# A change to a kernel

A Trainium2 kernel in raw Bass. Each change is traced through the code before it is run; then its result is given, and at the end why.

## The inputs

From the reference program:

~~~python
D_MODEL = 2048
BATCH = 1
SEQ = 256
DEPTH = 2
EXPAND = 2
W_MIX = EXPAND * D_MODEL
W_CONV = W_MIX // 2
CONV_GROUPS = 16
CONV_WIDTH = 3
N_RET_HEADS = 8
W_RET = W_MIX - W_CONV
RET_DV = W_RET // N_RET_HEADS
RET_DK = RET_DV // 2
W_QK = N_RET_HEADS * RET_DK
RET_CHUNK = 128
ROPE_THETA = 10000.0
NORM_EPS = 1e-6
W_IN_SPLITS = (W_CONV, W_CONV, W_CONV, W_CONV, W_QK, W_QK, W_RET, W_RET)
W_IN_TOTAL = sum(W_IN_SPLITS)
kernel_name = "hybrid_shortconv_retention_parallel_heads"
_drawn_inputs = setup_inputs
def setup_inputs(seed: int = 0) -> dict:
    key = jax.random.key(seed)
    ks = jax.random.split(key, 12)
    f32 = jnp.float32
    x = jax.random.normal(ks[0], (BATCH, SEQ, D_MODEL), f32)
    c = jax.random.normal(ks[1], (BATCH, D_MODEL), f32)
    offset = jax.random.randint(ks[2], (BATCH, 1), 0, 1024, dtype=jnp.int32)
    positions = jnp.arange(SEQ, dtype=jnp.int32)[None, :] + offset
    norm_pre = 1.0 + 0.05 * jax.random.normal(ks[3], (DEPTH, D_MODEL), f32)
    norm_post = 1.0 + 0.05 * jax.random.normal(ks[4], (DEPTH, D_MODEL), f32)
    w_ada = 0.1 * D_MODEL ** -0.5 * jax.random.normal(ks[5], (DEPTH, D_MODEL, 3 * D_MODEL), f32)
    b_ada = 0.01 * jax.random.normal(ks[6], (DEPTH, 3 * D_MODEL), f32)
    w_in = D_MODEL ** -0.5 * jax.random.normal(ks[7], (DEPTH, D_MODEL, W_IN_TOTAL), f32)
    conv_w = CONV_WIDTH ** -0.5 * jax.random.normal(ks[8], (DEPTH, CONV_WIDTH, W_CONV), f32)
    gn_gain = 1.0 + 0.05 * jax.random.normal(ks[9], (DEPTH, W_RET), f32)
    w_out = W_MIX ** -0.5 * jax.random.normal(ks[10], (DEPTH, W_MIX, D_MODEL), f32)
    return {"x": x, "c": c, "positions": positions, "norm_pre": norm_pre, "norm_post": norm_post,
            "w_ada": w_ada, "b_ada": b_ada, "w_in": w_in, "conv_w": conv_w,
            "gn_gain": gn_gain, "w_out": w_out}
def setup_inputs(seed=0):
    import zlib
    import numpy as np
    out = dict(_drawn_inputs(seed))
    spreads = {}
    factors = {'norm_pre': 6.423, 'norm_post': 8.0, 'b_ada': 3.971, 'gn_gain': 200.0}
    for name, (base, spread) in spreads.items():
        noise = np.random.default_rng([zlib.crc32(name.encode()), seed]).standard_normal(out[name].shape)
        drawn = base * np.exp(spread * noise) if base else spread * noise
        out[name] = __import__('jax').numpy.asarray(drawn.astype(out[name].dtype))
    for name, factor in factors.items():
        out[name] = (out[name] * factor).astype(out[name].dtype)
    return out
~~~

## The kernel

This version passes the check below. Parts that the changes do not touch are left out, as marked.

~~~python
import math
from contextlib import ExitStack
import numpy as np
import concourse.bass as bass
from concourse import mybir
F32 = mybir.dt.float32
F32R = mybir.dt.float32r
I32 = mybir.dt.int32
ALU = mybir.AluOpType
ACT = mybir.ActivationFunctionType
P = 128
D = 2048
S = 256
LAYERS = 2
KT = D // P
NT = S // P
W_CONV = 2048
HEADS = 8
DK, DV = 128, 256
W_QK = HEADS * DK
CONV_K = 3
EPS = 1e-6
COL_GB, COL_GC, COL_U, COL_G = 0, W_CONV, 2 * W_CONV, 3 * W_CONV
COL_Q = 4 * W_CONV
COL_V = COL_Q + 2 * W_QK
COL_GR = COL_V + HEADS * DV
BLK = 512
TILES = BLK // P
CK = 4
GROUPS = KT // CK
SLOTS = 4
QK, VV, GC, UU, GB, GG, GR = range(7)
BLOCKS = 7
TURNS = 4
CH_TURN = BLOCKS * GROUPS
CH_OUT = (2 * D // (CK * P)) * (D // BLK)
OUT_CH = 2 * D // (CK * P)
CH_LAYER = TURNS * CH_TURN + CH_OUT
POOL_G = 3
LEAD = 4
COL = 32
ADA_START = 8
ADA_TURN = (3, 1)
Z_TURN = 26
Z_OUT = D // P
Z_LAYER = TURNS * Z_TURN + Z_OUT
LO_TURN = 24
LO_LAYER = TURNS * LO_TURN + Z_OUT
PRM_B, PRM_PRE, PRM_POST, PRM_GN, PRM_C, PRM_CW = 0, 96, 128, 160, 192, 208
PRM = 304
def ada_before(layer):
    n = ADA_TURN[layer] * GROUPS
    at = [0] * (CH_TURN + LEAD)
    for i in range(n):
        at[LEAD + 1 + (i * (CH_TURN - LEAD)) // n] += 1
    return at
def mod_points(layer):
    return (GC, GB, GR) if layer == 0 else (GR,)
def build(nc, x, c, positions, norm_pre, norm_post, w_ada, b_ada, w_in, conv_w, gn_gain, w_out,
          consts, decay, out):
    ctx = ExitStack()
    with ctx:
        def sb(name, shape, dt=F32):
            return ctx.enter_context(nc.sbuf_tensor(name, shape, dt))
        def sem(name):
            return ctx.enter_context(nc.semaphore(name))
        xT = sb("xT", [P, KT, S])
        H = sb("H", [P, KT, 2 * S], F32R)
        Y2 = sb("Y2", [P, KT, 2 * S], F32R)
        yr = sb("yr", [P, KT, S])
        stage = sb("stage", [P, SLOTS, CK, BLK])
        w_hi = sb("w_hi", [P, 4, 2, BLK], F32R)
        w_lo = sb("w_lo", [P, 4, 2, BLK], F32R)
        bufA = sb("bufA", [P, 4, S])
        bufB = sb("bufB", [P, 4, S])
        bufC = sb("bufC", [P, 4, S])
        cu = sb("cu", [P, 4, S + 2])
# ... lines 78 to 87 left out
        ident = sb("ident", [P, P + 2])
        ones = sb("ones", [P, P])
# ... lines 90 to 94 left out
        ga = sb("ga", [P, KT])
        gp = sb("gp", [P, KT])
        stats = sb("stats", [P, 4, 6])
        mv = sb("mv", [P, 4, 2])
        rs4 = sb("rs4", [P, 4])
        nb4 = sb("nb4", [P, 4])
        warm = sb("warm", [P, 1])
        mhalf = sb("mhalf", [P, 4])
        var_t, rt, tmp_t = (cu[:, t, 2:S + 2] for t in range(3))
        Z = [ctx.enter_context(nc.psum_tensor(f"Z{t}", [P, 2 * S], F32)) for t in range(4)]
        SC = [ctx.enter_context(nc.psum_tensor(f"SC{t}", [P, 2 * S], F32)) for t in range(2)]
        IN = [ctx.enter_context(nc.psum_tensor(f"IN{t}", [P, 2 * S], F32)) for t in range(2)]
        s_par = sem("params_loaded")
        s_x = sem("x_loaded")
        s_pos = sem("positions_loaded")
# ... lines 110 to 142 left out
        s_o = sem("o_squared")
        s_gp = sem("gate_gain_done")
        s_ou = sem("o_gated")
        s_osum = sem("o_summed")
        s_xn = sem("x_new")
        s_xp = sem("x_new_last_group")
        s_rt = sem("o_rstd_done")
        s_xsq = sem("x_squared")
        s_xsum = sem("x_summed")
        s_var = sem("variance_done")
        s_adapart = sem("ada_chunk_multiplied")
        s_sqrt = sem("sqrt_done")
        s_hf = sem("h_done")
        s_h = sem("h_split")
        s_tp = sem("start_transposes")
        s_tpc = sem("start_copied")
        s_cs = sem("c_silu_done")
        s_tab = sem("angle_done")
# ... lines 161 to 164 left out
        s_oc = [sem("out_copied_v"), sem("out_copied_s")]
        s_out = sem("out_stored")
        s_vd = sem("vector_step")
# ... lines 168 to 171 left out
        def hold(eng, name):
            eng.sem_inc(s_held[name], 1)
        class Steps:
            def __init__(self, eng, s):
                self.eng, self.s, self.n, self.turn, self.per = eng, s, 0, None, 0
            def then(self, ins):
                ins.then_inc(self.s, 1)
                self.n += 1
                self.last = self.n if self.turn is None else self.n + self.turn * self.per
            def wait(self):
                self.eng.wait_ge(self.s, self.last)
            def loop(self, turn, per):
                self.turn, self.per, self.at = turn, per, self.n
            def end(self, turns):
                assert self.n - self.at == self.per, (self.n - self.at, self.per)
                self.n += self.per * (turns - 1)
                self.turn = None
        def stage_pos(layer, j, w):
            base = ADA_START * GROUPS
            for earlier in range(layer):
                base += TURNS * (CH_TURN + ADA_TURN[earlier] * GROUPS) + CH_OUT
            return base + w + sum(ada_before(layer)[:w + 1]) + j * (CH_TURN + ADA_TURN[layer] * GROUPS)
        def out_pos(layer, nb, w):
            return stage_pos(layer, TURNS, 0) + OUT_CH * nb + w
        def ck(layer, j, w):
            return CH_LAYER * layer + w + j * CH_TURN
        def ck_out(layer, nb, w):
            return CH_LAYER * layer + TURNS * CH_TURN + w + nb * OUT_CH
        def z_at(layer, j, b):
            return 4 + Z_LAYER * layer + 4 * b - (2 if b > VV else 0) + j * Z_TURN
        def zlo_at(layer, j, b):
            return LO_LAYER * layer + 4 * b - (4 if b > VV else 0) + j * LO_TURN
        def z_out(layer, nb):
            return 4 + Z_LAYER * layer + TURNS * Z_TURN + nb * 4
        def zlo_out(layer, nb):
            return LO_LAYER * layer + TURNS * LO_TURN + nb * 4
        def ada_no(layer, j, m):
            return ADA_START + (TURNS * ADA_TURN[0] if layer else 0) + m + j * ADA_TURN[layer]
        def ada_bank(b):
            return SC[1] if b == GC else IN[1]
        ADA_WHAT = (((0, 2), (1, 1), (1, 0)), ((1, 2),))
        @block.sync
        def _(sp):
            def load(slot, pos, dst, src, first=False):
                if not first:
                    sp.wait_ge(s_used, pos - SLOTS + 1)
                    hold(sp, "sp")
                sp.dma_start(dst, src).then_inc(s_stage[slot], 16)
            def rows(w, kc):
                return w[kc * CK * P:(kc + 1) * CK * P, :].rearrange("(a p) n -> p a n", p=P)
            sp.dma_start(ident[:, :], consts).then_inc(s_par, 16)
            pr = yr[:, :, :].rearrange("p t s -> p (t s)")
            for l in range(LAYERS):
# ... lines 225 to 230 left out
                sp.dma_start(bufA[48 * l:48 * l + 48, 2, 0:P],
                             conv_w[l, :, :].rearrange("k (r q) -> (k r) q", q=P)).then_inc(s_par, 16)
            sp.dma_start(bufA[96:112, 1, 0:P], c[0, :].rearrange("(r q) -> r q", q=P)).then_inc(s_par, 16)
            pos = 0
            for g in range(GROUPS):
# ... lines 236 to 287 left out
            for g in range(GROUPS):
                for i in range(NT):
                    sp.wait_ge(s_oc[i], g + 1)
                    sp.dma_start(out[0, i * P:(i + 1) * P, g * BLK:(g + 1) * BLK],
                                 stage[:, i, g, :]).then_inc(s_out, 16)
            sp.wait_ge(s_out, 16 * GROUPS * NT)
        @block.scalar
        def _(act):
            def split(slot, value, w, n, block=GROUPS):
                parity = w % 2
                act.wait_ge(s_stage[slot], value)
                for h in range(2):
                    act.wait_ge(s_pe, 4 * n + (4 if h or w % block == 1 else 2))
                    nc.scalar.copy(w_hi[:, 2 * parity + h, :, :],
                                   stage[:, slot, 2 * h:2 * h + 2, :]).then_inc(s_hi, 1)
            def z_low(pe, t, zlo, z):
                act.wait_ge(s_pe, pe)
                act.wait_ge(s_z, z)
                nc.scalar.copy(lo_sb[:, t % 2, :], Z[t][:, S:2 * S]).then_inc(s_zlo, 1)
            def ada_hi(k):
                act.wait_ge(s_acc, k + 1)
                act.wait_ge(s_mm, k)
                nc.scalar.copy(acc_hi[:, :], acc[:, :]).then_inc(s_ahi, 1)
            def sqrt(k):
                act.wait_ge(s_var, k)
                nc.scalar.activation(rt, var_t, ACT.Sqrt).then_inc(s_sqrt, 1)
            def x_squares(base, k):
                for g in range(GROUPS):
                    if k and g == POOL_G:
                        act.wait_ge(s_xp, k)
                    else:
                        act.wait_ge(s_xn, base + g + 1)
                    if g >= 2:
                        act.wait_ge(s_xsum, KT * k + 4 * (g - 1))
                    nc.scalar.activation((bufA, bufB)[g % 2][:, :, :], xT[:, 4 * g:4 * g + 4, :],
                                         ACT.Square).then_inc(s_xsq, 1)
            def h_hi(g, n):
                act.wait_ge(s_hf, n)
                nc.scalar.copy(H[:, 4 * g:4 * g + 4, 0:S], (bufA, bufB)[g % 2][:, :, :]).then_inc(s_yhi, 1)
            act.dma_start(bufC[:, 0, :].bitcast(I32),
                          positions.rearrange("a s -> (a s)").partition_broadcast(P)).then_inc(s_pos, 16)
# ... lines 329 to 331 left out
            for g in range(GROUPS):
                for i in range(2):
                    act.wait_ge(s_tp, 3 + 2 * g + i + 1)
                    nc.scalar.copy(xT[:, 4 * g + 2 * i:4 * g + 2 * i + 2, :],
                                   (SC, IN)[g % 2][i][:, :].rearrange("p (t s) -> p t s", t=2)).then_inc(s_xc, 1)
            act.wait_ge(s_xc, 2 * GROUPS)
            act.sem_inc(s_xn, GROUPS)
            def first_split(l, w):
                p = stage_pos(l, 0, w)
                act.wait_ge(s_k[w], 16 * ((TURNS + 1) * l + 1))
                split(p % SLOTS, 16 * (p // SLOTS + 1), w, ck(l, 0, w))
            x_squares(0, 0)
            ada_hi(0)
            ada_hi(1)
            sqrt(1)
            h_hi(0, 1)
            act.wait_ge(s_tab, 1)
            nc.scalar.activation(sin_t[:, :], bufC[:, 1, :], ACT.Sin).then_inc(s_sin, 1)
            nc.scalar.activation(cos_t[:, :], bufC[:, 1, :], ACT.Sin, scale=0.5).then_inc(s_sin, 1)
            for g in range(1, GROUPS):
                ada_hi(2 * g)
# ... lines 353 to 356 left out
            for l in range(LAYERS):
# ... lines 358 to 404 left out
                def out_block(nb, first=False, last=False):
                    for w in range(LEAD if first else 1, OUT_CH + (0 if last else 1)):
                        pos = out_pos(l, 0, w)
                        split(w % SLOTS, nb * (16 * OUT_CH // SLOTS) + 16 * (pos // SLOTS + 1), w,
                              ck_out(l, nb, w), OUT_CH)
                        if first and w < LEAD + GROUPS:
                            if w == LEAD:
                                act.wait_ge(s_pe, 8 + 4 * ck_out(l, 0, 0))
                                act.wait_ge(s_yr, 4 + 4 * TURNS * (l + 1))
                            q = 4 * (w - LEAD)
                            nc.scalar.copy(H[:, q:q + 4, 0:S], yr[:, q:q + 4, :]).then_inc(s_yhi, 1)
                    if not last:
                        out_z(nb, first)
                def out_z(nb, first=False):
                    for t in range(TILES):
                        z_low(8 + 4 * ck_out(l, nb, OUT_CH - 1) + t + 1, t, 0, z_out(l, nb) + max(0, t - 1))
                    if not first or l:
                        act.wait_ge(s_osum, KT * l + 4 * nb)
                    for t in range(TILES):
                        act.wait_ge(s_z, z_out(l, nb) + t + 1)
                        nc.scalar.activation(bufA[:, t, :], yr[:, bass.ds(nb * 4 + t, 1), :].rearrange("p o s -> p (o s)"),
                                             ACT.Square).then_inc(s_o, 1)
                    act.wait_ge(s_gp, l + 1)
                    act.wait_ge(s_o, KT * l + nb * 4 + 4)
                    for t in range(TILES):
                        o = yr[:, bass.ds(nb * 4 + t, 1), :].rearrange("p o s -> p (o s)")
                        nc.scalar.activation(o, o, ACT.Copy, scale=gp[:, bass.ds(nb * 4 + t, 1)]).then_inc(s_ou, 1)
                out_block(0, first=True)
                with act.Fori(1, 3) as nb:
                    out_block(nb)
                out_block(3, last=True)
                nc.scalar.activation(warm[:, :], ones[:, 0:1], ACT.Sqrt)
                if l < LAYERS - 1:
                    first_split(l + 1, 0)
                    out_z(3)
                    first_split(l + 1, 1)
                else:
                    out_z(3)
                sqrt(2 * l + 2)
                if l < LAYERS - 1:
                    x_squares(GROUPS + POOL_G * l, l + 1)
                    sqrt(2 * l + 3)
            for g in range(GROUPS):
                act.wait_ge(s_ot, 2 * g + 2)
                nc.scalar.copy(stage[:, 1, g, :], (SC, IN)[g % 2][1][:, :]).then_inc(s_oc[1], 1)
        @block.vector
        def _(dve):
            me = Steps(dve, s_vd)
            V = nc.vector
            def split(slot, parity, n, rest=None):
                for h in range(2):
                    dve.wait_ge(s_hi, 2 * n + h + 1)
                    ins = V.tensor_tensor(w_lo[:, 2 * parity + h, :, :], stage[:, slot, 2 * h:2 * h + 2, :],
                                          w_hi[:, 2 * parity + h, :, :].bitcast(F32), ALU.subtract)
                    ins.then_inc(s_lo, 1)
                if rest:
                    rest()
                dve.wait_ge(s_lo, 2 * n + 2)
                used(2 if rest else 1)
            def ada_chunk(slot, value, kc, first, part):
                if part[0] == 0:
                    dve.wait_ge(s_stage[slot], value)
                for a in part:
# ... lines 468 to 471 left out
                    else:
                        me.wait()
                        ins = V.scalar_tensor_tensor(acc[:, :], w, c_silu[:, k:k + 1], acc[:, :],
                                                     ALU.mult, ALU.add)
                    me.then(ins)
                me.wait()
            def ada_low(k):
                dve.wait_ge(s_ahi, k + 1)
                V.tensor_tensor(acc_lo[:, :], acc[:, :], acc_hi[:, :].bitcast(F32), ALU.subtract).then_inc(s_alo, 1)
            def used(count=1):
                dve.sem_inc(s_used, count)
            def mods(k, col, bank):
                dve.wait_ge(s_mm, k + 1)
                V.tensor_tensor(mod[:, bass.ds(col, 4)], ada_bank(bank)[:, 0:8:2], prm[:, bass.ds(col, 4)], ALU.add)\
                    .then_inc(s_mod, 1)
            def z_out_of(t, zlo, dst):
                dve.wait_ge(s_zlo, zlo)
                V.tensor_tensor(dst, Z[t][:, 0:S], lo_sb[:, t % 2, :], ALU.add).then_inc(s_z, 1)
            def variance(sources, start=True):
                for i, src in enumerate(sources):
                    if i == 0 and start:
                        ins = V.tensor_scalar(var_t, src, 1.0 / D, EPS, ALU.mult, ALU.add)
                    else:
                        me.wait()
                        ins = V.scalar_tensor_tensor(var_t, src, 1.0 / D, var_t, ALU.mult, ALU.add)
                    me.then(ins)
                me.wait()
            def rstd(k):
                dve.sem_inc(s_var, 1)
                dve.wait_ge(s_sqrt, k)
                me.then(V.reciprocal(rt, rt))
                me.wait()
                me.then(V.scalar_tensor_tensor(tmp_t, rt, -0.5, rt, ALU.mult, ALU.mult))
                me.wait()
                me.then(V.tensor_tensor(tmp_t, tmp_t, var_t, ALU.mult))
                me.wait()
                me.then(V.scalar_tensor_tensor(rt, tmp_t, 1.5, rt, ALU.add, ALU.mult))
                me.wait()
            def rt4():
                return rt.rearrange("p (o s) -> p o s", o=1).broadcast_to([P, 4, S])
            def h_group(l, g, n):
                buf = (bufA, bufB)[g % 2]
                me.then(V.scalar_tensor_tensor(ga[:, 4 * g:4 * g + 4], mod[:, 48 * l + KT + 4 * g:48 * l + KT + 4 * g + 4],
                                               1.0, prm[:, PRM_PRE + KT * l + 4 * g:PRM_PRE + KT * l + 4 * g + 4],
                                               ALU.add, ALU.mult))
                me.then(V.tensor_tensor(buf[:, :, :], xT[:, 4 * g:4 * g + 4, :], rt4(), ALU.mult))
                me.wait()
                for t in range(4):
                    k = 4 * g + t
                    ins = V.tensor_scalar(buf[:, t, :], buf[:, t, :], ga[:, k:k + 1],
                                          mod[:, 48 * l + k:48 * l + k + 1], ALU.mult, ALU.add)
                    me.then(ins)
                me.wait()
                dve.sem_inc(s_hf, 1)
                dve.wait_ge(s_yhi, n)
                V.tensor_tensor(H[:, 4 * g:4 * g + 4, S:2 * S], buf[:, :, :],
                                H[:, 4 * g:4 * g + 4, 0:S].bitcast(F32), ALU.subtract).then_inc(s_h, 1)
            V.memset(ones[:, :], 1.0).then_inc(s_tpc, 1)
            me.then(V.memset(cu[:, :, 0:2], 0.0))
            me.then(V.memset(ones_r[:, :].bitcast(F32), 1.0))
            dve.sem_inc(s_used, ADA_START * GROUPS)
            me.then(V.memset(c_cols[:, :, :], 0.0))
            me.wait()
            dve.sem_inc(s_tpc, 1)
            dve.sem_inc(s_z, 4)
# ... lines 537 to 545 left out
            for k in range(ADA_START):
                g, part = k // 2, 1 - k % 2
                dve.wait_ge(s_adapart, GROUPS * (k + 1))
                V.tensor_copy(acc[:, :], Z[2 + k % 2][:, :]).then_inc(s_acc, 1)
                ada_low(k)
                mods(k, KT * part + 4 * g, 1)
                if k == 1:
                    dve.wait_ge(s_xsum, KT)
                    variance([SC[0][:, 0:S]])
                    rstd(1)
                if k == ADA_START - 1:
                    split(stage_pos(0, 0, 0) % SLOTS, 0, ck(0, 0, 0))
                if part == 0:
                    dve.wait_ge(s_mod, k + 1)
                    h_group(0, g, g + 1)
            for l in range(LAYERS):
# ... lines 562 to 566 left out
                with dve.Fori(0, TURNS) as j:
                    me.loop(j, PER_TURN[l])
                    seen = 0
                    for w in range(LEAD, CH_TURN + LEAD):
# ... lines 571 to 620 left out
                        for k in (k for k in range(CONV_K) if CONV_STEPS[k] == (b, late)):
# ... lines 622 to 633 left out
                            if k < CONV_K - 1:
                                me.wait()
                            else:
                                ins.then_inc(s_cv, 1)
                        if (b, late) == (GG, 2):
                            dve.wait_ge(s_sg, TURNS * l + 1 + j)
                            dve.wait_ge(s_cg, TURNS * l + 1 + j)
                            V.tensor_tensor(bufC[:, :, :], bufC[:, :, :], bufA[:, :, :], ALU.mult).then_inc(s_y, 1)
                        if b in mod_points(l) and late == 1:
                            m = mod_points(l).index(b)
# ... lines 644 to 646 left out
                def out_block(nb, first=False, last=False):
                    for w in range(LEAD if first else 1, OUT_CH + (0 if last and l == LAYERS - 1 else 1)):
                        split(w % SLOTS, w % 2, ck_out(l, nb, w))
                        if first and w < LEAD + GROUPS:
                            q = 4 * (w - LEAD)
                            dve.wait_ge(s_yhi, yhi0 + TURNS + w - LEAD + 1)
                            V.tensor_tensor(H[:, q:q + 4, S:2 * S], yr[:, q:q + 4, :],
                                            H[:, q:q + 4, 0:S].bitcast(F32), ALU.subtract).then_inc(s_hr, 1)
                        if last and w == OUT_CH - 2:
                            dve.wait_ge(s_osum, KT * l + 12)
                            variance([IN[0][:, 0:S], IN[0][:, S:2 * S], IN[1][:, 0:S]])
                    for t in range(TILES):
                        z_out_of(t, zlo_out(l, nb) + t + 1,
                                 yr[:, bass.ds(nb * 4 + t, 1), :].rearrange("p o s -> p (o s)"))
                dve.wait_ge(s_mod, ada_no(l, TURNS, 0))
                V.tensor_tensor(gp[:, :], mod[:, 48 * l + 2 * KT:48 * l + 3 * KT],
                                prm[:, PRM_POST + KT * l:PRM_POST + KT * l + KT], ALU.mult).then_inc(s_gp, 1)
                dve.wait_ge(s_yr, 4 + 4 * TURNS * (l + 1))
                out_block(0, first=True)
                with dve.Fori(1, 3) as nb:
                    out_block(nb)
                out_block(3, last=True)
                dve.wait_ge(s_osum, KT * (l + 1))
                variance([IN[1][:, S:2 * S]], start=False)
                rstd(2 * l + 2)
                dve.sem_inc(s_rt, 1)
                for g in range(POOL_G):
                    dve.wait_ge(s_ou, KT * l + 4 * g + 4)
                    me.then(V.tensor_tensor(yr[:, 4 * g:4 * g + 4, :], yr[:, 4 * g:4 * g + 4, :], rt4(), ALU.mult))
                    me.wait()
                    V.tensor_tensor(xT[:, 4 * g:4 * g + 4, :], yr[:, 4 * g:4 * g + 4, :], xT[:, 4 * g:4 * g + 4, :],
                                    ALU.add).then_inc(s_xn, 1)
                if l < LAYERS - 1:
                    split(stage_pos(l + 1, 0, 1) % SLOTS, 1, ck(l + 1, 0, 1))
                    dve.wait_ge(s_xsum, KT * (l + 2))
                    variance([SC[0][:, 0:S]])
                    rstd(2 * l + 3)
                    for g in range(GROUPS):
                        h_group(l + 1, g, yhi0 + TURNS + GROUPS + g + 1)
            for g in range(GROUPS):
                dve.wait_ge(s_ot, 2 * g + 1)
                V.tensor_copy(stage[:, 0, g, :], (SC, IN)[g % 2][0][:, :]).then_inc(s_oc[0], 1)
        @block.gpsimd
        def _(pool):
            me = Steps(pool, s_pd)
            G = nc.gpsimd
            def step(ins):
                me.then(ins)
                me.wait()
            step(G.memset(mhalf[:, :], -0.5))
            ang, u, n = bufC[:, 1, :], bufC[:, 2, :], bufC[:, 3, :]
            pool.wait_ge(s_pos, 16)
            pool.wait_ge(s_par, 16 * 12)
            step(G.tensor_copy(u, bufC[:, 0, :].bitcast(I32)))
            step(G.tensor_scalar(ang, u, ident[:, P:P + 1], None, ALU.mult))
            turn = 2 * math.pi
# ... lines 703 to 711 left out
                    step(G.tensor_scalar(u, n, part * scale, None, ALU.mult))
                    step(G.tensor_tensor(ang, ang, u, ALU.subtract))
            edge = float(np.nextafter(np.float32(math.pi), np.float32(0)))
            step(G.tensor_scalar(ang, ang, edge, None, ALU.min))
            step(G.tensor_scalar(ang, ang, -edge, None, ALU.max))
            pool.sem_inc(s_tab, 1)
            pool.wait_ge(s_sin, 2)
            step(G.tensor_tensor(cos_t[:, :], cos_t[:, :], cos_t[:, :], ALU.mult))
            step(G.tensor_scalar(cos_t[:, :], cos_t[:, :], -2.0, 1.0, ALU.mult, ALU.add))
            step(G.tensor_scalar(sin_t[:, :], sin_t[:, :], ident[:, P + 1:P + 2], None, ALU.mult))
            def all4(t):
                return t[:, :].rearrange("p (o s) -> p o s", o=1).broadcast_to([P, 4, S])
            for l in range(LAYERS):
                with pool.Fori(0, TURNS) as j:
                    me.loop(j, 5)
                    pool.wait_ge(s_z, z_at(l, j, VV))
                    me.then(G.tensor_tensor(bufC[:, :, :], bufA[:, :, :], all4(cos_t), ALU.mult))
                    pool.wait_ge(s_swap, 2 * TURNS * l + 2 + 2 * j)
                    me.then(G.tensor_tensor(bufB[:, :, :], bufB[:, :, :], all4(sin_t), ALU.mult))
                    me.wait()
                    G.tensor_tensor(bufC[:, :, :], bufC[:, :, :], bufB[:, :, :], ALU.add).then_inc(s_rope, 1)
                    pool.wait_ge(s_mv, TURNS * l + 1 + j)
                    hold(pool, "pool")
                    me.then(G.tensor_scalar(rs4[:, :], mv[:, :, 1], EPS, None, ALU.add))
                    me.wait()
                    me.then(G.tensor_tensor(rs4[:, :], rs4[:, :], mhalf[:, :], ALU.pow))
                    me.then(G.tensor_scalar(nb4[:, :], mv[:, :, 0], -1.0, None, ALU.mult))
                    me.wait()
                    G.tensor_tensor(nb4[:, :], nb4[:, :], rs4[:, :], ALU.mult).then_inc(s_rs, 1)
                    pool.wait_ge(s_z, z_at(l, j, GB))
                    G.tensor_tensor(cu[:, :, 2:S + 2], bufA[:, :, :], bufB[:, :, :], ALU.mult).then_inc(s_cu, 1)
                    pool.wait_ge(s_cv, TURNS * l + 1 + j)
                    G.tensor_tensor(bufC[:, :, :], bufC[:, :, :], bufB[:, :, :], ALU.mult).then_inc(s_cg, 1)
                    me.end(TURNS)
                last = slice(4 * POOL_G, 4 * POOL_G + 4)
                pool.wait_ge(s_ou, KT * (l + 1))
                pool.wait_ge(s_rt, l + 1)
                step(G.tensor_tensor(yr[:, last, :], yr[:, last, :],
                                     rt.rearrange("p (o s) -> p o s", o=1).broadcast_to([P, 4, S]), ALU.mult))
                G.tensor_tensor(xT[:, last, :], yr[:, last, :], xT[:, last, :], ALU.add).then_inc(s_xp, 1)
        @block.tensor
        def _(pe):
            T = nc.tensor
            I = ident[:, 0:P]
            def order(tiles, last):
                if last:
                    return [(t, a) for t in range(tiles) for a in range(CK)]
                return [(t, 2 * h + a) for h in range(2) for t in range(tiles) for a in range(2)]
            def chunk(parity, n, kc, rhs, z, nk=GROUPS, ready=None):
                for t, a in order(TILES, kc == nk - 1):
                    if kc == 0 and a == 0:
# ... lines 763 to 797 left out
            def ada_sum(k, b):
                pe.wait_ge(s_alo, k + 1)
                for t in range(TILES):
                    T.matmul(ada_bank(b)[:, 2 * t:2 * t + 2], acc_hi[:, t * P:(t + 1) * P], ones_r[:, :], start=True, stop=False)
                    ins = T.matmul(ada_bank(b)[:, 2 * t:2 * t + 2], acc_lo[:, t * P:(t + 1) * P], ones_r[:, :], start=False, stop=True)
                ins.then_inc(s_mm, 1)
            def x_sum(k):
                for g in range(GROUPS):
                    pe.wait_ge(s_xsq, GROUPS * k + g + 1)
                    for t in range(4):
                        T.matmul(SC[0][:, 0:S], ones[:, :], (bufA, bufB)[g % 2][:, t, :], start=g == 0 and t == 0,
                                 stop=g == 3 and t == 3).then_inc(s_xsum, 1)
            pe.wait_ge(s_par, 16 * 12)
            for i, n in enumerate((96, 112, 96)):
                T.transpose(Z[i][:, 0:n], bufA[0:n, i, 0:P], ident[0:n, 0:n]).then_inc(s_tp, 1)
            def x_transposes():
                pe.wait_ge(s_x, 32)
                rows = yr[:, :, :].rearrange("p t s -> p (t s)")
                for g in range(GROUPS):
                    if g >= 2:
                        pe.wait_ge(s_xc, 2 * (g - 1))
                    for i in range(2):
                        for q in range(2):
                            for tok in range(NT):
                                col = tok * D + (4 * g + 2 * i + q) * P
                                ins = T.transpose((SC, IN)[g % 2][i][:, q * S + tok * P:q * S + (tok + 1) * P],
                                                  rows[:, col:col + P], I)
                        ins.then_inc(s_tp, 1)
# ... lines 826 to 828 left out
            for k in range(ADA_START):
                if k >= 2:
                    pe.wait_ge(s_acc, k - 1)
                for kc in range(GROUPS):
                    pe.wait_ge(s_stage[kc], 16 * (k + 1))
                    for a in range(CK):
                        ins = T.matmul(Z[2 + k % 2][COL * a:COL * (a + 1), :], c_cols[:, CK * kc + a, :], stage[:, kc, a, :],
                                       start=kc == 0, stop=kc == GROUPS - 1)
                    ins.then_inc(s_adapart, 1)
                if k == 0:
                    x_transposes()
                if k == 1:
                    x_sum(0)
                if k:
                    if k > 1:
                        pe.wait_ge(s_mod, k - 1)
# ... lines 845 to 847 left out
            for l in range(LAYERS):
# ... lines 849 to 884 left out
                                ins.then_inc(s_tr, 1)
                        if b in mod_points(l):
                            ada_sum(ada_no(l, j, mod_points(l).index(b)), b)
                def o_sum(nb):
                    pe.wait_ge(s_o, KT * l + 4 + 4 * nb)
                    for t in range(4):
                        dst = (IN[nb // 2][:, (nb % 2) * S:(nb % 2 + 1) * S])
                        T.matmul(dst, ones[:, :], bufA[:, t, :], start=t == 0, stop=t == 3).then_inc(s_osum, 1)
                def src(k):
                    return Y2[:, k, :] if k < KT else H[:, k - KT, :]
                for nb in range(D // BLK):
                    for w in range(OUT_CH):
                        if nb == 0:
                            if w < GROUPS:
# ... lines 899 to 901 left out
                        chunk(w % 2, ck_out(l, nb, w), w, src, lambda t: z_out(l, nb) - 4 + t + 1, nk=OUT_CH)
                        if w == 1 and nb:
                            if nb == 1:
                                pe.wait_ge(s_mod, ada_no(l, TURNS, 0))
                            o_sum(nb - 1)
                o_sum(D // BLK - 1)
                if l < LAYERS - 1:
                    x_sum(l + 1)
            for g in range(GROUPS):
                if g == POOL_G:
                    pe.wait_ge(s_xp, LAYERS)
                else:
                    pe.wait_ge(s_xn, GROUPS + POOL_G * (LAYERS - 1) + g + 1)
                if g >= 2:
                    pe.wait_ge(s_oc[0], g - 1)
                    pe.wait_ge(s_oc[1], g - 1)
                for i in range(NT):
                    for t in range(4):
                        ins = T.transpose((SC, IN)[g % 2][i][:, t * P:(t + 1) * P],
                                          xT[:, 4 * g + t, i * P:(i + 1) * P], I)
                    ins.then_inc(s_ot, 1)
PER_TURN = [ADA_TURN[l] * GROUPS * CK + 4 + (CONV_K - 1) * TILES for l in range(LAYERS)]
FRONT = 1
CONV_STEPS = ((UU, 2), (GB, 0), (GB, 2))
def constants():
    half = DK // 2
    f = (np.float32(10000.0) ** (-np.arange(half, dtype=np.float32) / np.float32(half))).astype(np.float32)
    cst = np.zeros((P, P + 2), np.float32)
    cst[:, :P] = np.eye(P, dtype=np.float32)
    cst[:, P] = np.concatenate([f, f])
    cst[:, P + 1] = np.concatenate([-np.ones(half), np.ones(half)])
    gamma = 1.0 - 2.0 ** (-5.0 - np.arange(HEADS))
    diff = np.arange(S)[None, :] - np.arange(P)[:, None]
    dec = np.where(diff[None] >= 0, gamma[:, None, None] ** np.maximum(diff, 0)[None], 0.0) * DK ** -0.5
    dec = dec.reshape(TURNS, 2, P, S).transpose(0, 2, 1, 3)
    dec = np.concatenate([dec, dec[:1]])
    return cst, np.ascontiguousarray(dec.astype(np.float32))
_INS = ["x", "c", "positions", "norm_pre", "norm_post", "w_ada", "b_ada", "w_in", "conv_w", "gn_gain", "w_out"]
def kernel(**inputs):
# ... lines 941 to 944 left out
    for name in _INS:
        a = np.ascontiguousarray(inputs[name])
        arrays[f"in_{name}"] = a
        args.append(nc.dram_tensor(f"in_{name}", a.shape, mybir.dt.from_np(a.dtype), kind="ExternalInput").ap())
    for name, a in zip(("consts", "decay"), constants()):
        arrays[name] = a
        args.append(nc.dram_tensor(name, a.shape, F32, kind="ExternalInput").ap())
    args.append(nc.dram_tensor("out", (1, S, D), F32, kind="ExternalOutput").ap())
# ... lines 953 to 956 left out
~~~

## The check

Each version is built for the chip and then run in the instruction-level simulator with its race detector on. The run must end, and the outputs must be finite and agree with the reference within bounds. A version can fail by a data race, a semaphore race, a deadlock, NaN or inf, wrong values, a read of memory that it has not written, or a refusal by the build. The simulator fills memory that was never written with NaN and refuses most reads of bytes that still belong to an earlier tile.

## Change 1, to the kernel above

~~~diff
--- before.py
+++ after.py
@@ -98,9 +98,10 @@
         mv = sb("mv", [P, 4, 2])
         rs4 = sb("rs4", [P, 4])
         nb4 = sb("nb4", [P, 4])
-        warm = sb("warm", [P, 1])
+        var2 = sb("var2", [P, NT])
+        rs2 = sb("rs2", [P, NT])
         mhalf = sb("mhalf", [P, 4])
-        var_t, rt, tmp_t = (cu[:, t, 2:S + 2] for t in range(3))
+        diag, rt_sb = (cu[:, t, 2:S + 2] for t in range(2))
         Z = [ctx.enter_context(nc.psum_tensor(f"Z{t}", [P, 2 * S], F32)) for t in range(4)]
         SC = [ctx.enter_context(nc.psum_tensor(f"SC{t}", [P, 2 * S], F32)) for t in range(2)]
         IN = [ctx.enter_context(nc.psum_tensor(f"IN{t}", [P, 2 * S], F32)) for t in range(2)]
@@ -146,12 +147,15 @@
         s_osum = sem("o_summed")
         s_xn = sem("x_new")
         s_xp = sem("x_new_last_group")
-        s_rt = sem("o_rstd_done")
+        s_rt2 = sem("o_rstd_spread_again")
+        s_rtsb = sem("o_rstd_copied")
         s_xsq = sem("x_squared")
         s_xsum = sem("x_summed")
         s_var = sem("variance_done")
         s_adapart = sem("ada_chunk_multiplied")
-        s_sqrt = sem("sqrt_done")
+        s_pow = sem("rstd_done")
+        s_diag = sem("rstd_on_diagonals")
+        s_rt = sem("rstd_spread")
         s_hf = sem("h_done")
         s_h = sem("h_split")
         s_tp = sem("start_transposes")
@@ -308,9 +312,6 @@
                 act.wait_ge(s_acc, k + 1)
                 act.wait_ge(s_mm, k)
                 nc.scalar.copy(acc_hi[:, :], acc[:, :]).then_inc(s_ahi, 1)
-            def sqrt(k):
-                act.wait_ge(s_var, k)
-                nc.scalar.activation(rt, var_t, ACT.Sqrt).then_inc(s_sqrt, 1)
             def x_squares(base, k):
                 for g in range(GROUPS):
                     if k and g == POOL_G:
@@ -343,7 +344,6 @@
             x_squares(0, 0)
             ada_hi(0)
             ada_hi(1)
-            sqrt(1)
             h_hi(0, 1)
             act.wait_ge(s_tab, 1)
             nc.scalar.activation(sin_t[:, :], bufC[:, 1, :], ACT.Sin).then_inc(s_sin, 1)
@@ -433,17 +433,16 @@
                 with act.Fori(1, 3) as nb:
                     out_block(nb)
                 out_block(3, last=True)
-                nc.scalar.activation(warm[:, :], ones[:, 0:1], ACT.Sqrt)
                 if l < LAYERS - 1:
                     first_split(l + 1, 0)
                     out_z(3)
                     first_split(l + 1, 1)
                 else:
                     out_z(3)
-                sqrt(2 * l + 2)
+                act.wait_ge(s_rt2, l + 1)
+                nc.scalar.copy(rt_sb, IN[1][:, S:2 * S]).then_inc(s_rtsb, 1)
                 if l < LAYERS - 1:
                     x_squares(GROUPS + POOL_G * l, l + 1)
-                    sqrt(2 * l + 3)
             for g in range(GROUPS):
                 act.wait_ge(s_ot, 2 * g + 2)
                 nc.scalar.copy(stage[:, 1, g, :], (SC, IN)[g % 2][1][:, :]).then_inc(s_oc[1], 1)
@@ -487,34 +486,24 @@
             def z_out_of(t, zlo, dst):
                 dve.wait_ge(s_zlo, zlo)
                 V.tensor_tensor(dst, Z[t][:, 0:S], lo_sb[:, t % 2, :], ALU.add).then_inc(s_z, 1)
-            def variance(sources, start=True):
-                for i, src in enumerate(sources):
-                    if i == 0 and start:
-                        ins = V.tensor_scalar(var_t, src, 1.0 / D, EPS, ALU.mult, ALU.add)
-                    else:
-                        me.wait()
-                        ins = V.scalar_tensor_tensor(var_t, src, 1.0 / D, var_t, ALU.mult, ALU.add)
-                    me.then(ins)
+            def rstd(k, banks):
+                for i in range(NT):
+                    me.then(V.tensor_scalar(var2[:, i:i + 1], banks[i][:, 0:1], 1.0 / D, EPS, ALU.mult, ALU.add))
                 me.wait()
-            def rstd(k):
                 dve.sem_inc(s_var, 1)
-                dve.wait_ge(s_sqrt, k)
-                me.then(V.reciprocal(rt, rt))
-                me.wait()
-                me.then(V.scalar_tensor_tensor(tmp_t, rt, -0.5, rt, ALU.mult, ALU.mult))
-                me.wait()
-                me.then(V.tensor_tensor(tmp_t, tmp_t, var_t, ALU.mult))
-                me.wait()
-                me.then(V.scalar_tensor_tensor(rt, tmp_t, 1.5, rt, ALU.add, ALU.mult))
-                me.wait()
-            def rt4():
-                return rt.rearrange("p (o s) -> p o s", o=1).broadcast_to([P, 4, S])
+                dve.wait_ge(s_pow, k)
+                for i in range(NT):
+                    ins = V.tensor_scalar(diag[:, i * P:(i + 1) * P], ident[:, 0:P], rs2[:, i:i + 1], None, ALU.mult)
+                ins.then_inc(s_diag, 1)
+                dve.wait_ge(s_rt, k)
+            def spread(bank):
+                return bank[:, S:2 * S].rearrange("p (o s) -> p o s", o=1).broadcast_to([P, 4, S])
             def h_group(l, g, n):
                 buf = (bufA, bufB)[g % 2]
                 me.then(V.scalar_tensor_tensor(ga[:, 4 * g:4 * g + 4], mod[:, 48 * l + KT + 4 * g:48 * l + KT + 4 * g + 4],
                                                1.0, prm[:, PRM_PRE + KT * l + 4 * g:PRM_PRE + KT * l + 4 * g + 4],
                                                ALU.add, ALU.mult))
-                me.then(V.tensor_tensor(buf[:, :, :], xT[:, 4 * g:4 * g + 4, :], rt4(), ALU.mult))
+                me.then(V.tensor_tensor(buf[:, :, :], xT[:, 4 * g:4 * g + 4, :], spread(SC[0]), ALU.mult))
                 me.wait()
                 for t in range(4):
                     k = 4 * g + t
@@ -551,8 +540,7 @@
                 mods(k, KT * part + 4 * g, 1)
                 if k == 1:
                     dve.wait_ge(s_xsum, KT)
-                    variance([SC[0][:, 0:S]])
-                    rstd(1)
+                    rstd(1, SC)
                 if k == ADA_START - 1:
                     split(stage_pos(0, 0, 0) % SLOTS, 0, ck(0, 0, 0))
                 if part == 0:
@@ -652,9 +640,6 @@
                             dve.wait_ge(s_yhi, yhi0 + TURNS + w - LEAD + 1)
                             V.tensor_tensor(H[:, q:q + 4, S:2 * S], yr[:, q:q + 4, :],
                                             H[:, q:q + 4, 0:S].bitcast(F32), ALU.subtract).then_inc(s_hr, 1)
-                        if last and w == OUT_CH - 2:
-                            dve.wait_ge(s_osum, KT * l + 12)
-                            variance([IN[0][:, 0:S], IN[0][:, S:2 * S], IN[1][:, 0:S]])
                     for t in range(TILES):
                         z_out_of(t, zlo_out(l, nb) + t + 1,
                                  yr[:, bass.ds(nb * 4 + t, 1), :].rearrange("p o s -> p (o s)"))
@@ -667,20 +652,17 @@
                     out_block(nb)
                 out_block(3, last=True)
                 dve.wait_ge(s_osum, KT * (l + 1))
-                variance([IN[1][:, S:2 * S]], start=False)
-                rstd(2 * l + 2)
-                dve.sem_inc(s_rt, 1)
+                rstd(2 * l + 2, IN)
                 for g in range(POOL_G):
                     dve.wait_ge(s_ou, KT * l + 4 * g + 4)
-                    me.then(V.tensor_tensor(yr[:, 4 * g:4 * g + 4, :], yr[:, 4 * g:4 * g + 4, :], rt4(), ALU.mult))
+                    me.then(V.tensor_tensor(yr[:, 4 * g:4 * g + 4, :], yr[:, 4 * g:4 * g + 4, :], spread(IN[0]), ALU.mult))
                     me.wait()
                     V.tensor_tensor(xT[:, 4 * g:4 * g + 4, :], yr[:, 4 * g:4 * g + 4, :], xT[:, 4 * g:4 * g + 4, :],
                                     ALU.add).then_inc(s_xn, 1)
                 if l < LAYERS - 1:
                     split(stage_pos(l + 1, 0, 1) % SLOTS, 1, ck(l + 1, 0, 1))
                     dve.wait_ge(s_xsum, KT * (l + 2))
-                    variance([SC[0][:, 0:S]])
-                    rstd(2 * l + 3)
+                    rstd(2 * l + 3, SC)
                     for g in range(GROUPS):
                         h_group(l + 1, g, yhi0 + TURNS + GROUPS + g + 1)
             for g in range(GROUPS):
@@ -693,6 +675,9 @@
             def step(ins):
                 me.then(ins)
                 me.wait()
+            def rstd(k):
+                pool.wait_ge(s_var, k)
+                G.tensor_tensor(rs2[:, :], var2[:, :], mhalf[:, 0:NT], ALU.pow).then_inc(s_pow, 1)
             step(G.memset(mhalf[:, :], -0.5))
             ang, u, n = bufC[:, 1, :], bufC[:, 2, :], bufC[:, 3, :]
             pool.wait_ge(s_pos, 16)
@@ -715,6 +700,7 @@
             step(G.tensor_scalar(ang, ang, edge, None, ALU.min))
             step(G.tensor_scalar(ang, ang, -edge, None, ALU.max))
             pool.sem_inc(s_tab, 1)
+            rstd(1)
             pool.wait_ge(s_sin, 2)
             step(G.tensor_tensor(cos_t[:, :], cos_t[:, :], cos_t[:, :], ALU.mult))
             step(G.tensor_scalar(cos_t[:, :], cos_t[:, :], -2.0, 1.0, ALU.mult, ALU.add))
@@ -743,12 +729,15 @@
                     pool.wait_ge(s_cv, TURNS * l + 1 + j)
                     G.tensor_tensor(bufC[:, :, :], bufC[:, :, :], bufB[:, :, :], ALU.mult).then_inc(s_cg, 1)
                     me.end(TURNS)
+                rstd(2 * l + 2)
                 last = slice(4 * POOL_G, 4 * POOL_G + 4)
                 pool.wait_ge(s_ou, KT * (l + 1))
-                pool.wait_ge(s_rt, l + 1)
+                pool.wait_ge(s_rtsb, l + 1)
                 step(G.tensor_tensor(yr[:, last, :], yr[:, last, :],
-                                     rt.rearrange("p (o s) -> p o s", o=1).broadcast_to([P, 4, S]), ALU.mult))
+                                     rt_sb.rearrange("p (o s) -> p o s", o=1).broadcast_to([P, 4, S]), ALU.mult))
                 G.tensor_tensor(xT[:, last, :], yr[:, last, :], xT[:, last, :], ALU.add).then_inc(s_xp, 1)
+                if l < LAYERS - 1:
+                    rstd(2 * l + 3)
         @block.tensor
         def _(pe):
             T = nc.tensor
@@ -801,12 +790,19 @@
                     T.matmul(ada_bank(b)[:, 2 * t:2 * t + 2], acc_hi[:, t * P:(t + 1) * P], ones_r[:, :], start=True, stop=False)
                     ins = T.matmul(ada_bank(b)[:, 2 * t:2 * t + 2], acc_lo[:, t * P:(t + 1) * P], ones_r[:, :], start=False, stop=True)
                 ins.then_inc(s_mm, 1)
+            def square_sums(banks, squares, t, first, last, done):
+                for i in range(NT):
+                    ins = T.matmul(banks[i][:, 0:1], squares[:, t, i * P:(i + 1) * P], ones[:, 0:1], start=first, stop=last)
+                ins.then_inc(done, 1)
+            def spread(k, banks):
+                pe.wait_ge(s_diag, k)
+                for bank, done in zip(banks, (s_rt, s_rt2)):
+                    T.matmul(bank[:, S:2 * S], ones[:, :], diag, start=True, stop=True).then_inc(done, 1)
             def x_sum(k):
                 for g in range(GROUPS):
                     pe.wait_ge(s_xsq, GROUPS * k + g + 1)
                     for t in range(4):
-                        T.matmul(SC[0][:, 0:S], ones[:, :], (bufA, bufB)[g % 2][:, t, :], start=g == 0 and t == 0,
-                                 stop=g == 3 and t == 3).then_inc(s_xsum, 1)
+                        square_sums(SC, (bufA, bufB)[g % 2], t, g == 0 and t == 0, g == 3 and t == 3, s_xsum)
             pe.wait_ge(s_par, 16 * 12)
             for i, n in enumerate((96, 112, 96)):
                 T.transpose(Z[i][:, 0:n], bufA[0:n, i, 0:P], ident[0:n, 0:n]).then_inc(s_tp, 1)
@@ -835,6 +831,8 @@
                         ins = T.matmul(Z[2 + k % 2][COL * a:COL * (a + 1), :], c_cols[:, CK * kc + a, :], stage[:, kc, a, :],
                                        start=kc == 0, stop=kc == GROUPS - 1)
                     ins.then_inc(s_adapart, 1)
+                    if (k, kc) == (3, 0):
+                        spread(1, SC[:1])
                 if k == 0:
                     x_transposes()
                 if k == 1:
@@ -888,8 +886,7 @@
                 def o_sum(nb):
                     pe.wait_ge(s_o, KT * l + 4 + 4 * nb)
                     for t in range(4):
-                        dst = (IN[nb // 2][:, (nb % 2) * S:(nb % 2 + 1) * S])
-                        T.matmul(dst, ones[:, :], bufA[:, t, :], start=t == 0, stop=t == 3).then_inc(s_osum, 1)
+                        square_sums(IN, bufA, t, nb == 0 and t == 0, nb == 3 and t == 3, s_osum)
                 def src(k):
                     return Y2[:, k, :] if k < KT else H[:, k - KT, :]
                 for nb in range(D // BLK):
@@ -905,8 +902,10 @@
                                 pe.wait_ge(s_mod, ada_no(l, TURNS, 0))
                             o_sum(nb - 1)
                 o_sum(D // BLK - 1)
+                spread(2 * l + 2, IN)
                 if l < LAYERS - 1:
                     x_sum(l + 1)
+                    spread(2 * l + 3, SC[:1])
             for g in range(GROUPS):
                 if g == POOL_G:
                     pe.wait_ge(s_xp, LAYERS)
@@ -921,7 +920,7 @@
                                           xT[:, 4 * g + t, i * P:(i + 1) * P], I)
                     ins.then_inc(s_ot, 1)
 PER_TURN = [ADA_TURN[l] * GROUPS * CK + 4 + (CONV_K - 1) * TILES for l in range(LAYERS)]
-FRONT = 1
+FRONT = 3
 CONV_STEPS = ((UU, 2), (GB, 0), (GB, 2))
 def constants():
     half = DK // 2
~~~

### Trace

1. Hunks in order.
 - Allocations: `warm` goes. `var2`, `rs2` ([P, 2]) arrive. `diag` and `rt_sb` name rows 0 and 1 of `cu`; the `var_t`/`rt`/`tmp_t` views go.
 - Semaphores: old `s_rt` and `s_sqrt` go; `s_rt2`, `s_rtsb`, `s_pow`, `s_diag` and a new `s_rt` arrive.
 - Scalar: `sqrt` and its calls go, and the warm-up goes. A copy `rt_sb <- IN[1][:, S:2 * S]` is added per layer.
 - Vector: `variance` goes. `rstd(k, banks)` reads column 0 of two banks and writes `diag`. `spread(bank)` reads PSUM columns S:2S in `h_group` (SC[0]) and the residual update (IN[0]). The early variance in `out_block` goes.
 - GpSimd: `rstd(k)` is called for 1, 2l+2 and 3; the last group reads `rt_sb` after `s_rtsb`.
 - Tensor: `square_sums` writes column 0 of both SC or both IN banks. `spread(k, banks)` writes columns S:2S. Calls are at (k, kc) == (3, 0), after the last `o_sum`, and after `x_sum(l + 1)`.
 - `FRONT` goes from 1 to 3; its use is in left-out lines, so nothing is claimed on it.

2. Do the sums have the right shape? `squares[:, t, i*P:(i+1)*P]` is the stationary [128, 128] operand and `ones[:, 0:1]` the moving one. The matmul computes lhsT.T @ rhs, so output partition p holds the sum for token i*128+p. `diag` is `ident` times `rs2[:, i:i+1]` in block i. `ones` as lhsT against `diag` puts token s's value in column s on all partitions: the same layout as the old `rt`. The power -0.5 of (sum/D + EPS) is the reciprocal root. Values hold.

3. Operand legality. `spread(bank)` is one PSUM input beside an SBUF one on VectorE. In the changed instructions GpSimd touches only `var2`, `mhalf`, `rs2`, `rt_sb` and `yr`, all SBUF. ScalarE reads IN[1]. Matmul outputs are fp32 of 1 and 256 columns in one bank. `mhalf[:, 0:NT]` was written by the memset step before `rstd(1)`. Growth in SBUF is a few bytes.

4. Start-up for deadlock. Vector k=1: `s_acc` reaches 2, then mods, then `s_xsum` 16, then `s_var` 1 and a wait on `s_pow` 1. GpSimd reaches `rstd(1)` after the angle work, which needs only `s_pos` and `s_par`. Vector raises `s_diag` to 1 and waits `s_rt` 1. Tensor at k=3 needs `s_acc` 2, raised before the Vector wait, and `s_stage[0]` 64 (the load's waits are left out). After kc=0 it does `spread(1, SC[:1])`, so `s_rt` is 1. Scalar waits `s_hf` 1 before the sines; GpSimd waits `s_sin` only after its `rstd(1)`. No cycle appears on the printed lines.

5. Counts. `spread` calls run k = 1, 2, 3, 4: `s_rt` ends 1, 2, 3, 4, matching Vector's `wait_ge(s_rt, k)`. `s_rt2` rises only at k=2 and 4, to 1 and 2, matching `l + 1`. `s_pow` rises 1, 2, 3, 4. `s_xsum` is still one increment per t, 16 per sum; `s_osum` is 16 per layer.

6. Layer end, l=0, for a cycle. Vector `s_var` 2; GpSimd leaves its loop, pow; Vector `s_diag` 2; Tensor `spread(2, IN)`; Scalar copies to `rt_sb`, `s_rtsb` 1; GpSimd finishes the last group, `s_xp` 1; Scalar squares group 3; Tensor `x_sum(1)`; Vector `s_var` 3; GpSimd is at `rstd(3)`. It advances.

7. Accumulation bits: is the IN group cut between nb=0 and nb=3? The group starts with `nb == 0 and t == 0`. `o_sum(0)` runs at nb=1 after `s_mod` shows the last ada result read. The out loop writes Z otherwise, so no other `start=True` hits IN until `spread(2l+2)`. That clears bits only, after Vector read column 0 (`s_var`, then `s_pow`, then `s_diag`). Sound.

8. Reuse of `diag`: the second matmul of `spread(2, IN)` still reads it after `s_rt` 2. Vector rewrites `diag` in `rstd(3)` after `s_xsum` 32, which later in-order matmuls raise. That closes it. `rs2` is rewritten only after `s_var`, which follows Vector's `s_rt` wait.

9. Reads of SC[0] in `h_group`: who overwrites SC[0] meanwhile? In the start-up the later ada rounds use Z[2], Z[3] and `ada_bank(1)`, which is IN[1]. The attention writers of SC are partly left out. On the printed side, `spread(3)` is Tensor's last printed SC write before the next layer, whose projections need the H that these reads produce.

10. Now the reads of IN[0] in the residual update: who overwrites IN[0] meanwhile? For l=0, Tensor goes on with `x_sum(1)` and `spread(3)` into SC only. For l=1, Tensor leaves the layer loop after `spread(4, IN)` and enters the final transposes. They write `(SC, IN)[g % 2][i][:, t * P:(t + 1) * P]`, t = 0..3, the whole bank.
 - g=0: waits `s_xn` >= 4 + 3 + 0 + 1 = 8; writes SC[0], SC[1].
 - g=1: waits `s_xn` >= 9; writes all of IN[0] and IN[1]. The `s_oc` waits start at g=2.

 `s_xn` is 4 from start-up and 7 after layer 0. In layer 1, Vector raises it to 8 after group 0, to 9 after group 1, to 10 after group 2. So the g=1 transposes are released while Vector's group 2 still has `V.tensor_tensor(yr[...], yr[...], spread(IN[0]), ALU.mult)` to issue or run. That reads IN[0][:, 256:512], which Tensor's t=2 and t=3 transposes overwrite. No semaphore from group 2's read reaches Tensor before it: `s_xn` 10 is waited only at g=2.

11. Could something hold Tensor incidentally? Group 2's wait `s_ou` >= 16 + 8 + 4 = 28 is on ScalarE's progress, not Tensor's. Tensor has only the g=0 transposes before g=1, and g=0 may run during Vector's group 1. When `s_xn` hits 9, both the Vector read and the Tensor write are free. The Trainium skill's PSUM page adds that two engines on the same bank and quadrant at once collide even at different columns; here even the columns overlap.

12. IN[1] likewise: ScalarE's `nc.scalar.copy(rt_sb, IN[1][:, S:2 * S])` raises `s_rtsb`, which only GpSimd waits. Tensor's g=1 transposes into IN[1] wait on Vector's `s_xn` 9. Vector waited `s_rt`, not `s_rtsb`; its `s_ou` waits cover ScalarE work before the copy. That pair is unordered as well, though the copy will usually be early. The old code read `rt` from SBUF here, so the final transposes had nothing to harm.

13. Weighing: start-up, counts, deadlock and values hold on the printed lines. The unordered pair in step 10 exists on every schedule, with both sides released by the same increment. The spoiled scale for group 2 could also give wrong values, but the race detector should report the unordered accesses first. The forecast is a data race on IN[0] in the last layer, between Vector's group 2 multiply and the final g=1 transposes.

Verdict before the run: it fails with a data race (chance of passing: 5 in 100).

### Result

The version failed with a data race.

~~~text
PsumBankConflict: PSUM bank conflict (core 0): PE WRITE(IN0) and the earlier DVE READ(IN0) both use PSUM bank 6, partitions 0-31, and nothing orders them: the earlier instruction is DVE instruction #1452 and engine PE is only synchronized with DVE instructions through #1451.
Prior Instruction I-5670 : DVE TensorTensor wait:S[o_gated]>=28 out=[dt.float32@yr_set+2048:[[4096, 128], [1, 1024]]] in=[dt.float32@yr_set+2048:[[4096, 128], [1, 1024]], dt.float32@IN0_set+256:[[512, 128], [0, 4], [1, 256]]] op=AluOpType.mult  update:S[vector_step]++1
Current Instruction I-11130 :  PE Matmult wait:S[x_new]>=9 out=[dt.float32@IN0_set:[[512, 128], [1, 128]]] in=[dt.float32@ident_set:[[130, 128], [1, 128]], dt.float32@xT_set+1024:[[4096, 128], [1, 128]]] start_tensor_calc=True stop_tensor_calc=True is_transpose=True tile_size=(128, 128) tile_position=(0, 0) 
~~~

## Trying a fix

Step 10 found this fault: PE's transpose waiting x_new>=9 overwrites IN0, whose DVE instruction #1452, waiting o_gated>=28, still reads it, while PE is synchronized only through #1451. Step 12's ScalarE copy from IN[1] is the same slip, so both readers need waits before g=1.

~~~diff
--- before.py
+++ after.py
@@ -911,5 +911,7 @@
                     pe.wait_ge(s_xp, LAYERS)
                 else:
-                    pe.wait_ge(s_xn, GROUPS + POOL_G * (LAYERS - 1) + g + 1)
+                    pe.wait_ge(s_xn, GROUPS + POOL_G * (LAYERS - 1) + (POOL_G if g else 1))
+                if g == 1:
+                    pe.wait_ge(s_rtsb, LAYERS)
                 if g >= 2:
                     pe.wait_ge(s_oc[0], g - 1)
~~~

At g=1 Tensor now waits for s_xn 10, raised after group 2's multiply has finished, and for s_rtsb 2, raised by the ScalarE copy. Both IN banks are then free. Neither producer needs a final transpose: spread(4, IN) precedes them, so no cycle appears. Group 0 writes only SC and keeps 8. The refused access came near the end of the kernel; the remaining risk is mainly wrong values or a hidden ordering fault in left-out lines. Chance of passing: 90 in 100.

The patched version passed the check.

The pass confirms that waiting for `s_xn` 10 orders group 2's read of IN[0] before the g=1 transposes. The `s_rtsb` wait closes the pair of step 12, but no run tested it alone; the patched version was not run on a chip. The patch cures the fault and keeps the whole change. It gives up the overlap of the g=1 transposes with group 2's multiply, and with its add, which reads no PSUM.

## Why change 1 failed

The rule is in the Trainium skill's PSUM page: accesses by two engines to one bank and quadrant must be kept apart, whatever their columns. Before the change `rt` lay in SBUF, which the final transposes never write. On a chip the fault could do harm if the two accesses overlap or the read comes late: the page says such a collision raises an error and colliding reads return wrong data, and a late read would take transposed x as its scale.

The trace in hindsight. The forecast before the run of the change was right. Step 10 decided it, and step 11 closed the incidental protections; its note on bank and quadrant fits the reported pair, whose columns are disjoint: the first transpose writes columns 0 to 127 and the read takes 256 to 511. Step 13 is wrong that one increment released both sides: by the message the read waits only for `o_gated` >= 28, beside its place in Vector's order, and `x_new` 9 releases only the transposes. For the same reason step 11 goes too far in calling both free once `s_xn` is 9; the pair is unordered all the same. Step 12's second pair is unordered on the printed lines but not named by the message; the patched version orders it with the wait on `s_rtsb`. Step 9 rested partly on left-out attention lines, and step 4 on left-out load waits. The pass of the patched version, in the simulator, settles the doubts over deadlock, sums and `FRONT = 3`.

To carry over. When a value moves from SBUF into a PSUM bank, find the next access that another engine makes to the same bank and quadrant, at any columns, and check that it is ordered after the last read of the value, not only after an earlier one of the same loop.
